# A change to a kernel

A Trainium2 kernel in raw Bass. Each change is traced through the code before it is run; then its result is given, and at the end why.

## The inputs

From the reference program:

~~~python
D_MODEL = 1024
BATCH = 1
SEQ = 512
DEPTH = 1
CHUNK = 64
EPS = 1e-6
ATT_HEADS = 16
ATT_KV_HEADS = 2
HEAD_DIM = 64
ATT_GROUP = ATT_HEADS // ATT_KV_HEADS
ATT_WIDTH = ATT_HEADS * HEAD_DIM
KV_WIDTH = ATT_KV_HEADS * HEAD_DIM
WINDOW = 128
WINDOW_CHUNKS = WINDOW // CHUNK
KEY_BLOCK = (WINDOW_CHUNKS + 1) * CHUNK
ROPE_DIM = HEAD_DIM // 4
ROPE_THETA = 500000.0
SG_BLOCK = 128
SG_GROUPS = 8
SG_WIDTH = 1024
SG_GROUP_WIDTH = SG_WIDTH // SG_GROUPS
N_BRANCHES = 2
IN_SIZES = [ATT_WIDTH, KV_WIDTH, KV_WIDTH, ATT_WIDTH,
            SG_WIDTH, SG_WIDTH, SG_WIDTH,
            N_BRANCHES * D_MODEL]
IN_WIDTH = int(sum(IN_SIZES))
IN_SPLITS = [int(s) for s in np.cumsum(IN_SIZES)[:-1]]
N_META = 16
D_MIX = D_MODEL
D_POOL = D_MIX // 4
POOL_WINDOWS = (2, 4, 8, 16)
POOL_GROUPS = len(POOL_WINDOWS)
POOL_GW = D_POOL // POOL_GROUPS
D_CONV = D_MIX // 4
CONV_K = 31
D_RNN = D_MIX - D_POOL - D_CONV
RG_HEADS = 8
RG_HD = D_RNN // RG_HEADS
RG_CONV_K = 4
RG_C = 8.0
def setup_inputs(seed=0):
    out = dict(first_inputs(seed))
    for name, value in second_inputs(seed + 1).items():
        if name != "x":
            out[name + "_2"] = value
    return out
def setup_inputs(seed=0):
    import zlib
    import numpy as np
    out = dict(_drawn_inputs(seed))
    spreads = {}
    factors = {'b_merge': 23.925,
     'att_sinks': 48.332,
     'sg_ln_g': 8.0,
     'sg_ln_b': 40.453,
     'convb_dw_b_2': 5.869,
     'convb_ln_g_2': 3.67,
     'convb_ln_b_2': 8.0,
     'rg_b_a_2': 62.499,
     'rg_b_x_2': 42.084,
     'sg_b': 3.02}
    for name, (base, spread) in spreads.items():
        noise = np.random.default_rng([zlib.crc32(name.encode()), seed]).standard_normal(out[name].shape)
        drawn = base * np.exp(spread * noise) if base else spread * noise
        out[name] = __import__('jax').numpy.asarray(drawn.astype(out[name].dtype))
    for name, factor in factors.items():
        out[name] = (out[name] * factor).astype(out[name].dtype)
    return out
~~~

## The kernel

This version passes the check below. Parts that the changes do not touch are left out, as marked.

~~~python
import concourse.bass as bass
from concourse import mybir
from contextlib import ExitStack
F32 = mybir.dt.float32
R32 = mybir.dt.float32r
ALU = mybir.AluOpType
ACT = mybir.ActivationFunctionType
AX = mybir.AxisListType
D = 1024
S = 512
NM = 16
SM = S + NM
# ... lines 13 to 45 left out
def build(nc, t):
    with ExitStack() as ctx:
# ... lines 48 to 54 left out
        T = lambda fn, *w, **k: q.op("pe", fn, *w, **k)
        A = lambda fn, *w, **k: q.op("act", fn, *w, **k)
        V = lambda fn, *w, **k: q.op("dve", fn, *w, **k)
# ... lines 58 to 64 left out
        NRAW, NW = 2, 3
        raw = sb("raw", [128, NRAW, 8, 256])
        whi = sb("whi", [128, NW, 8, 128], R32)
        wlo = sb("wlo", [128, NW, 8, 128], R32)
        P = sb("P", [128, 2048])
# ... lines 70 to 77 left out
        ps = ctx.enter_context(nc.psum_tensor("ps", [128, 8, 512], F32))
        F1, F2, F3, F4 = (Fm[:, i, 0:4096].rearrange("p (k n) -> p k n", k=8) for i in range(4))
# ... lines 80 to 85 left out
        g_n, g_f, g_m, g_u, g_l = (vec[:, 8 * i:8 * i + 8] for i in range(5))
# ... lines 87 to 101 left out
        bank_free = [None] * 8
# ... lines 103 to 105 left out
        F3f = F3.rearrange("p k n -> p (k n)")
# ... lines 107 to 112 left out
        def vector_rows():
# ... lines 114 to 139 left out
            got["vec"] = V(lambda e: e.tensor_copy(vec[:, 88:150], ps[:, 6, 128:190]), em)
            bank_free[6] = got["vec"]
# ... lines 142 to 144 left out
        blocks, tiles = [], []
        def cols(nm, r0, c0, n, kk=8, per=2):
            for c in range(n):
                tiles.extend((len(blocks), i, per) for i in range(per))
# ... lines 149 to 165 left out
        cols("w_in_2", 0, 0, 1)
        cols("w_in_2", 0, 768, 2)
        for i in range(2):
            cols("w_out_2", 0, 512 * i, 1, 2, 1)
            cols("w_out_2", 512, 512 * i, 1, 4)
        for i in (1, 0):
            cols("w_out_2", 256, 512 * i, 1, 2, 1)
        for i in range(4):
            cols("w_up_2", 0, 1024 * i, 4)
            cols("w_down_2", 1024 * i, 0, 4)
        d_raw = [dsem(f"d_raw{i}") for i in range(NRAW)]
        d_first = [dsem(f"d_first{i}") for i in range(2)]
        raw_ev, raw_used, hi_ev, lo_ev, w_used = [], [], [], [], []
        first_raw, first_hi, first_lo = [], {}, {}
        fed = [0, 0]
        def raw_block(b):
            _, _, _, kk, per = blocks[b]
            return raw[:, b % NRAW].rearrange("p k n -> p (k n)")[:, 0:1024 * per].rearrange("p (k n) -> p k n", k=kk)
        def load_block():
            b = fed[0]
            nm, r0, c0, kk, per = blocks[b]
            src = t[nm][0][r0:r0 + 128 * kk, c0:c0 + 1024 // kk * per].rearrange("(k p) n -> p k n", p=128)
            used = raw_used[b - NRAW] if b >= NRAW else None
            raw_ev.append(q.dma("sp", raw_block(b), src, d_raw[b % NRAW], used))
            fed[0] += 1
        def load_first(h):
            nm, r0, c0, kk, per = blocks[0]
            src = t[nm][0][r0 + 512 * h:r0 + 512 * h + 512, c0:c0 + 256].rearrange("(k p) n -> p k n", p=128)
            first_raw.append(q.dma("sp", raw_block(0)[:, 4 * h:4 * h + 4], src, d_first[h], *e_x[:h]))
# ... lines 195 to 201 stand in the diff
                                                          f(whi[:, i, cut]), ALU.subtract), eh, signal=(part == 1))
            first_hi[i, h], first_lo[i, h] = eh, el
# ... lines 204 to 215 stand in the diff
                        ps[:, banks[i], :], w[:, i, k], x[:, k], start=(k == 0 and w is whi and x is Hh), stop=last),
                        signal=last)
                    if last:
                        evs[i] = ev
            at[0] = 2
            w_used.extend(evs)
            return evs
        def feed(upto):
            while fed[1] < min(upto, len(tiles)):
                j = fed[1]
                b, i, per = tiles[j]
                while fed[0] < min(b + NRAW, len(blocks)) and fed[0] - NRAW < len(raw_used):
                    load_block()
                s, kk = j % NW, blocks[b][3]
                n = 1024 // kk
                src = raw_block(b)[:, :, i * n:i * n + n]
                used = w_used[j - NW] if j >= NW else None
                eh = A(lambda e, s=s, src=src, kk=kk: e.activation(wtile(whi, s, kk), src, ACT.Copy), raw_ev[b], used)
                hi_ev.append(eh)
                for part in range(4):
                    cut = ((slice(part * kk // 4, (part + 1) * kk // 4), slice(None)) if kk >= 4
                           else (slice(None), slice(part * n // 4, (part + 1) * n // 4)))
                    el = G(lambda e, s=s, src=src, kk=kk, cut=cut: e.tensor_tensor(
                        wtile(wlo, s, kk)[:, *cut], src[:, *cut], f(wtile(whi, s, kk))[:, *cut], ALU.subtract),
                        eh, signal=(part == 3))
                lo_ev.append(el)
                if i == per - 1:
                    raw_used.append(lo_ev[-1])
# ... lines 244 to 278 left out
        def product(groups, xh, xl, kev, ks=range(8), kk=8, first=True, last=True, mid=None, tail=0):
# ... lines 280 to 285 left out
            ks = list(ks)
            order = []
            for part in (ks[:len(ks) - tail], ks[len(ks) - tail:]):
                order += [(k, whi, x) for k in part for x in (xh, xl)] + [(k, wlo, xh) for k in part]
            half_way = (0, len(order) // 2) if len(groups) == 1 else (len(groups) // 2, 0)
            evs = []
            for g, banks in enumerate(groups):
                if first:
                    q.wait("pe", *[bank_free[bk] for bk, _, _ in banks])
                for n, (k, w, x) in enumerate(order):
# ... lines 296 to 301 left out
                    for i, (bk, c0, c1) in enumerate(banks):
                        def mm(e, w=w, x=x, bk=bk, c0=c0, c1=c1, k=k, g=g,
                               st=(first and n == 0), sp=(last and n == len(order) - 1)):
                            wt = wtile(w, s, kk)[:, k % kk, 128 * g:128 * g + 128]
                            return e.matmul(ps[:, bk, 0:c1 - c0], wt, x[:, k, c0:c1], start=st, stop=sp)
                        ev = T(mm, signal=(n == len(order) - 1 and i == len(banks) - 1))
                evs.append(ev)
            w_used.append(ev)
            tick()
            return evs
# ... lines 312 to 332 left out
        raw_ev.append(first_raw[1])
        fed[0] = 1
        q.wait("sp", e_x[1])
        load_block()
        e_rope = load(rope, t["c_rope"], "d_rope")
        e_sink = load(sinkb, sink_src.broadcast_to([128, 16]), "d_sink")
        for i in range(16):
            T(lambda e: e.matmul(ps[:, 2, 0:128], ones[:], ones[:], start=True, stop=True), e_ones, signal=False)
        em = T(lambda e: e.transpose(ps[:, 3, 0:8], rows[0][0:8], ident[0:8, 0:8]), e_gr, e_id)
        e_gn = V(lambda e: e.tensor_copy(g_n, ps[:, 3, 0:8]), em)
        bank_free[3] = e_gn
        hev = []
        def x_turn(k):
            bk = 4 + k % 4
            for i in range(4):
                ev = T(lambda e, i=i: e.transpose(ps[:, bk, 128 * i:128 * i + 128], xn[:, i, 128 * k:128 * k + 128],
                                                  ident[:]), e_x[k // 4], e_id, bank_free[bk], signal=(i == 3))
            return ev
        def x_split(k, ev):
            bk = 4 + k % 4
            eh = A(lambda e: e.activation(Hh[:, k], ps[:, bk, :], ACT.Copy, scale=g_n[:, k:k + 1]), ev, e_gn)
            el = V(lambda e: e.scalar_tensor_tensor(Hl[:, k], ps[:, bk, :], g_n[:, k:k + 1], f(Hh[:, k]), ALU.mult,
                                                    ALU.subtract), eh)
            bank_free[bk] = el
            hh_ev.append(eh)
            hev.append([el])
        hh_ev = []
        parts = P[:, 1024:1072].rearrange("p (t h s) -> p t h s", t=4, h=2)
        means = P[:, 1072:1080].rearrange("p (t s) -> p t s", t=4)
        def row_stats(h):
# ... lines 363 to 372 stand in the diff
        e_r = None
        def second_half():
            nonlocal e_r
            for k in range(4, 8):
                x_split(k, x_turn(k))
                if k < 6:
                    first_part(k - 4, 1)
            hi_ev.extend([None, None])
            lo_ev.extend([first_lo[0, 1], first_lo[1, 1]])
            raw_used.append(first_lo[1, 1])
            fed[1] = 2
            feed(3)
            e0 = row_stats(1)
            for i in range(4):
                ev = V(lambda e, i=i: e.bn_aggr(means[:, i], parts[:, i].rearrange("p h s -> p (h s)")), e0)
            e1 = V(lambda e: e.tensor_tensor(rr, means[:, :, 0], means[:, :, 0], ALU.mult), ev)
            e1 = V(lambda e: e.scalar_tensor_tensor(rr, rr, EPS, means[:, :, 1], ALU.add, ALU.add), e1)
            e_ss.append(e1)
            e2 = V(lambda e: e.reciprocal(rr, rr), e1)
            e_r = A(lambda e: e.activation(rr, rr, ACT.Sqrt), e2)
        def spread(dst, r, bank, e_rr):
            s, fr = new_tmp()
            d4 = tmp[:, s, 0:512].rearrange("p (i n) -> p i n", i=4)
            idb = ident[:].rearrange("p (o n) -> p o n", o=1).broadcast_to([128, 4, 128])
            rb = r.rearrange("p (i o) -> p i o", o=1).broadcast_to([128, 4, 128])
            ed = V(lambda e: e.tensor_tensor(d4, idb, rb, ALU.mult), e_rr, e_id, fr)
            yield
            em = T(lambda e: e.matmul(ps[:, bank, :], ones[:], tmp[:, s, 0:512], start=True, stop=True), ed, e_ones,
# ... lines 401 to 411 left out
        def single(xh, xl, kev, ks=range(8), nb=4, tail=0):
            bk = one_bank(nb)
            return bk, product([[(bk, 0, 512)]], xh, xl, kev, ks, tail=tail)[0]
# ... lines 415 to 422 left out
        def split(dh, dl, src, *w):
            ea = A(lambda e: e.activation(dh, src, ACT.Copy), *w)
# ... lines 425 to 427 left out
        def rotate(bk, em, done):
# ... lines 429 to 432 left out
            eb = V(lambda e: e.tensor_tensor(tmp[:, s, 0:512], ps[:, bk, :], rope[:, 0, :], ALU.mult), em,
                   got["rope"], fr)
            bank_free[bk] = eb
            ea = V(lambda e: e.tensor_tensor(ps[:, pb, :], ps[:, pb, :], rope[:, 1, :], ALU.mult), e0)
            ec = V(lambda e: e.tensor_tensor(tmp[:, s, 0:512], tmp[:, s, 0:512], ps[:, pb, :], ALU.add), ea, eb)
# ... lines 438 to 443 left out
        def k_split(s, er):
            for g in range(2):
                o, x = 64 * g, 64 - 64 * g
                ea = A(lambda e, g=g, o=o: e.activation(kdh[o:o + 64, g], tmp[o:o + 64, s, 0:512], ACT.Copy), er)
# ... lines 448 to 451 left out
                ec = A(lambda e, g=g, o=o, x=x: e.activation(kdh[x:x + 64, g], f(kdh[o:o + 64, g]), ACT.Copy), ea)
                ed = A(lambda e, g=g, o=o, x=x: e.activation(kdl[x:x + 64, g], f(kdl[o:o + 64, g]), ACT.Copy), eb)
# ... lines 454 to 459 left out
        def q_done(k):
            j, e2 = k // 2, k % 2
            def done(s, er):
                q_ev[k] = []
                for b in range(2):
                    o, x, y = 64 * b, 64 - 64 * b, q_at(b)[:, j, :, e2]
                    src = tmp[o:o + 64, s, 0:512].rearrange("p (n c) -> p n c", n=8)
                    ea = A(lambda e, y=y, o=o, src=src: e.activation(y[o:o + 64], src, ACT.Copy), er)
# ... lines 468 to 471 left out
        got = {}
        def v_turn(bk, em):
# ... lines 474 to 482 left out
            got["v"] = V(lambda e: e.tensor_tensor(vv[:, :, :, 64:128], pv, f(vv[:, :, :, 0:64]), ALU.subtract), ea)
            bank_free[6] = got["v"]
        def meta_steps():
            mss = sm[0:16, 24:25]
            e0 = A(lambda e: e.activation(P[0:16, 1024:2048], mt, ACT.Square, accum_out=mss), vs_["meta"])
            e1 = V(lambda e: e.tensor_scalar(mss, mss, 1.0 / D, EPS, ALU.mult, ALU.add), e0)
# ... lines 489 to 496 left out
            e5 = T(lambda e: e.matmul(ps[:, 7, 128:144], ones[0:16, :], md, start=True, stop=True), e4)
            V(lambda e: e.tensor_copy(metaT[:].rearrange("p k n -> p (k n)"), ps[:, 7, 0:128]), e5)
            rm = sm[:, 42:58]
            got["meta"] = V(lambda e: e.tensor_copy(rm, ps[:, 7, 128:144]), e5)
            bank_free[7] = got["meta"]
        def first_factors():
# ... lines 503 to 505 left out
            got["rope"] = V(lambda e: e.tensor_tensor(rope, rope, both, ALU.mult), e_Rb, e_rope)
# ... lines 507 to 530 left out
        e_v = got["v"]
        e_metaT = got["meta"]
        e_vec = got["vec"]
        def before(evs, what, i):
            return evs[(what, i)] if i >= 0 else None
# ... lines 536 to 539 left out
        e_p0 = V(lambda e: e.memset(P[:], 0.0), got["meta"], e_ss[-1])
# ... lines 541 to 577 left out
        def at_exp(i):
# ... lines 579 to 583 left out
            for b in range(2):
                for t in range(2):
                    c0, _, W = span_of(p, t)
                    e5 = A(lambda e, b=b, t=t, c0=c0, W=W: e.activation(
# ... lines 588 to 590 left out
        def at_norm(i):
            u, W = i % 2, 128 if i < 4 else 256
            _, _, es, den, _, rs, rd = at_small(i)
            e7 = V(lambda e: e.tensor_tensor(den, rs, es, ALU.add), st[("e", i)])
# ... lines 595 to 598 left out
        def at_turn(i):
# ... lines 600 to 607 left out
            ea = A(lambda e: e.activation(pth[:, 0:nk], ps[:, 6:6 + nk, :], ACT.Copy), ev, before(st, "pv", i - 1))
# ... lines 609 to 611 left out
        def at_pv(i):
# ... lines 613 to 626 left out
            ea = A(lambda e: e.activation(o2, ps[64:128, 3, :], ACT.Copy), ev, fr)
            half_sum = []
            for b in (1, 0):
                x = slice(256 * b, 256 * b + 256)
                half_sum.append(V(lambda e, b=b, x=x: e.tensor_tensor(
                    ps[64 * b:64 * b + 64, 3, x], ps[0:64, 3, x], tmp[0:64, s, x], ALU.add), ea))
            release(s, half_sum[1])
            for n, b in enumerate((1, 0)):
# ... lines 635 to 656 left out
        for dst, evs in ((F3, vs_ev), (F4, u_ev)):
            for k in range(8):
                bk, em = h_product(3)
                evs.append(scaled(dst[:, k], bk, RB, em, *q_ev[7], e_vec))
        aev = []
        for k in range(8):
# ... lines 663 to 669 left out
            for buf, evs in ((F3, vs_ev), (F4, u_ev)):
                evs[k] = A(lambda e, k=k, buf=buf: e.activation(buf[:, k], buf[:, k], ACT.Gelu), evs[k])
# ... lines 672 to 704 left out
        def sg_block(i):
            for k in range(8):
                ev = T(lambda e, k=k: e.transpose(ps[:, 4 + k // 4, 128 * (k % 4):128 * (k % 4) + 128],
                                                  F3[:, k, 128 * i:128 * i + 128], ident[:]),
# ... lines 709 to 717 left out
            e3 = V(lambda e: e.tensor_scalar(mv[:, 1:2], mv[:, 1:2], EPS, None, ALU.add), e2)
            e4 = V(lambda e: e.reciprocal(mv[:, 1:2], mv[:, 1:2]), e3)
            yield
            e5 = A(lambda e: e.activation(mv[:, 1:2], mv[:, 1:2], ACT.Sqrt), e4)
            e6 = V(lambda e: e.tensor_scalar(vn, vb, mv[:, 0:1], mv[:, 1:2], ALU.subtract, ALU.mult), e5,
# ... lines 723 to 726 left out
            e8 = V(lambda e: e.tensor_tensor(vn, vn, bbc, ALU.add), e7)
# ... lines 728 to 730 left out
            for g in range(8):
                c = slice(128 * g, 128 * g + 128)
                o = slice(128 * (g % 4), 128 * (g % 4) + 128)
                for n, (a, b) in enumerate(((vnh, wth), (vnh, wtl), (vnl, wth))):
# ... lines 735 to 740 left out
            e1 = V(lambda e: e.tensor_tensor(t1, mixed, bsb, ALU.add), ev, before(sg, "u", i - 1))
# ... lines 742 to 785 left out
        def small_weights():
            e0 = V(lambda e: e.memset(P[:, 0:1280], 0.0), sg[("u", 3)])
            sem = dsem("d_sw")
            for a, nm in enumerate(("rg_w_a_2", "rg_w_x_2")):
# ... lines 790 to 798 left out
            got["sw"] = split(sh, sl, smallw, ev, sg[("m", 3)])
# ... lines 800 to 804 left out
        for n in range(8):
            _, e1 = gate(8 + n, F3[:, n], sg["turned"])
# ... lines 807 to 809 left out
        e_sw = got["sw"]
        xt_ev = []
        def x_again():
            for k in range(8):
# ... lines 814 to 818 left out
                ec = A(lambda e, k=k, bk=bk: e.activation(F4[:, k], ps[:, bk, :], ACT.Copy), ev, aev[k][0])
# ... lines 820 to 822 left out
        def decay():
# ... lines 824 to 827 left out
            e3 = V(lambda e: e.tensor_scalar(a[2], a[1], 2.0, None, ALU.add), e2)
            e4 = V(lambda e: e.reciprocal(a[2], a[2]), e3)
            e5 = V(lambda e: e.tensor_tensor(a[1], a[1], a[2], ALU.mult), e4)
            e6 = V(lambda e: e.tensor_tensor(a[2], a[1], a[1], ALU.mult), e5)
            ev = V(lambda e: e.tensor_scalar(a[3], a[2], 1.0 / 17, 1.0 / 15, ALU.mult, ALU.add), e6)
            for d in (13, 11, 9, 7, 5, 3, 1):
                ev = V(lambda e: e.tensor_tensor(a[3], a[3], a[2], ALU.mult), ev)
                ev = V(lambda e, d=d: e.tensor_scalar(a[3], a[3], 1.0 / d, None, ALU.add), ev)
            ev = V(lambda e: e.tensor_tensor(a[3], a[3], a[1], ALU.mult), ev)
            e7 = V(lambda e: e.tensor_scalar(a[0], a[0], 0.0, None, ALU.max), e1)
            ev = V(lambda e: e.scalar_tensor_tensor(a[3], a[3], 2.0, a[0], ALU.mult, ALU.add), ev, e7)
# ... lines 839 to 843 left out
        for n in range(8):
            bk, em = single(A8h, A8l, aev)
            s, fr = new_tmp()
            e0 = scaled(tmp[:, s, 0:512], bk, F3[:, n], em, gs_ev[n], fr)
            e1 = V(lambda e, s=s, n=n: e.tensor_tensor(F1[:, n], F1[:, n], tmp[:, s, 0:512], ALU.add), e0, y_ev[n])
# ... lines 849 to 852 left out
        e_fm = V(lambda e: e.tensor_tensor(fm, g_f, g_m, ALU.mult), e_vec)
# ... lines 854 to 859 left out
        sq = [P[:, 512 * i:512 * i + 512] for i in range(4)]
# ... lines 861 to 863 left out
        e_gf2 = V(lambda e: e.tensor_tensor(gf2, g_f, g_f, ALU.mult), e_vec)
        def square_sum(src, n, weighted, *w):
            dst = sq[n % 2] if n else sq[2]
            free = sq_free[n % 2] if n else acc_ev
            ea = A(lambda e: e.activation(dst, src, ACT.Square), *free, *w)
            if n:
                acc_ev[0] = V(lambda e: e.tensor_tensor(sq[2], sq[2], dst, ALU.add), ea, acc_ev[0])
            else:
                acc_ev[0] = ea
            if weighted and n == 0:
                acc_ev[1] = V(lambda e: e.tensor_scalar(sq[3], dst, gf2[:, 0:1], None, ALU.mult), ea, e_gf2,
                              acc_ev[1])
            elif weighted:
                acc_ev[1] = V(lambda e: e.scalar_tensor_tensor(sq[3], dst, gf2[:, n:n + 1], sq[3], ALU.mult,
                                                               ALU.add), ea, acc_ev[1])
# ... lines 879 to 882 left out
            sums = ((0, sq[2], acc_ev[0]),) + (((4, sq[3], acc_ev[1]),) if weighted else ())
# ... lines 884 to 891 left out
            got["ss"] = em
        u2ev = []
        x1_ev = []
        for n in range(8):
            bk, em = single(Hh, Hl, yev)
            e0 = V(lambda e, bk=bk, n=n: e.tensor_tensor(F3[:, n], ps[:, bk, :], F4[:, n], ALU.add), em, xt_ev[n],
                   e_sgo)
            bank_free[bk] = e0
            x1_ev.append(e0)
            e1 = V(lambda e, n=n: e.tensor_scalar(AMh[:, n, 16:SM], F3[:, n], fm[:, n:n + 1], None, ALU.mult),
                   e0, e_fm, e_sgo)
            e2 = V(lambda e, n=n: e.scalar_tensor_tensor(AMl[:, n, 16:SM], F3[:, n], fm[:, n:n + 1],
                                                         f(AMh[:, n, 16:SM]), ALU.mult, ALU.subtract), e1)
            u2ev.append([e2, e_mc])
            last_sum = square_sum(F3[:, n], n, True, e0)
# ... lines 907 to 913 left out
        def pair_scaled(out, b, em, *w):
            src = ps[:, b:b + 2, 0:264]
            ev = V(lambda e: e.tensor_tensor(half(out), src, half(Rb[:]), ALU.mult), em, got["R2"], *w)
# ... lines 917 to 920 left out
        cxp = A14[:, 1084:3208].rearrange("p (c n) -> p c n", c=4)
# ... lines 922 to 931 left out
        e_f4 = x1_ev[7]
# ... lines 933 to 937 left out
        cg_ev, hs_ev, w_ev, cgm = [None] * 4, [None] * 4, {}, [None] * 4
        def cx(c, b, em):
            cx_ev.append(pair_scaled(cxp[:, c, 3:531], b, em, z1, e_f1, e_f2))
            xc_ev.append(A(lambda e: e.activation(xc[:, c], cxp[:, c, 0:SM], ACT.Identity, scale=rw[:, c, 0:1],
                                                  bias=rc_b[:, c:c + 1]), cx_ev[c], e_f4))
        def rg_conv(c):
            for k in range(1, 4):
                xc_ev[c] = V(lambda e, k=k: e.scalar_tensor_tensor(xc[:, c], cxp[:, c, k:k + SM], rw[:, c, k:k + 1],
                                                                   xc[:, c], ALU.mult, ALU.add), xc_ev[c])
        def rg_high(c):
            hi_x.append(A(lambda e: e.activation(gin[c][0], xc[:, c], ACT.Copy), xc_ev[c], e_wo))
        def rg_low(c):
            lo_x.append(V(lambda e: e.tensor_tensor(gin[c][1], xc[:, c], f(gin[c][0]), ALU.subtract), hi_x[c], e_wo))
        def rg_gate(c, a):
            xh, xl = gin[c]
            for n, (m, x) in enumerate(((sh, xh), (sh, xl), (sl, xh))):
# ... lines 954 to 959 left out
            w_ev[c, a] = bank_free[4] = bank_free[5] = A(lambda e: e.activation(
                half(w), ps[:, 4:6, 0:264], ACT.Sigmoid, bias=(b_a, b_x)[a][:, c:c + 1]), em,
                got["ss"], e_f4, *([hs_ev[c - 2]] if c > 1 else []))
        def rg_exps(c0):
            for c in (c0, c0 + 1):
                w = w_set[c % 2]
                w_ev[c, 2] = A(lambda e, c=c, w=w: e.activation(w[2], w[0], ACT.Tanh, scale=c8p[:, c:c + 1]),
                               w_ev[c, 0], e_c8, *([hs_ev[c - 2]] if c > 1 else []))
            for c in (c0, c0 + 1):
                w = w_set[c % 2]
                w_ev[c, 0] = A(lambda e, c=c, w=w: e.activation(w[0], w[0], ACT.Exp, scale=c8n[:, c:c + 1]),
                               w_ev[c, 2])
            for c in (c0, c0 + 1):
                w = w_set[c % 2]
                w_ev[c, 3] = A(lambda e, c=c, w=w: e.activation(cxp[:, c, 0:SM], w[0], ACT.Square), w_ev[c, 0],
                               xc_ev[c])
        def rg_input(c):
            w = w_set[c % 2]
            w_ev[c, 1] = V(lambda e: e.tensor_tensor(w[1], w[1], xc[:, c], ALU.mult), w_ev[c, 1])
        def rg_root(c0):
            for c in (c0, c0 + 1):
                w = w_set[c % 2]
                w_ev[c, 2] = V(lambda e, c=c, w=w: e.scalar_tensor_tensor(w[2], cxp[:, c, 0:SM], 1.0, w[2], ALU.add,
                                                                          ALU.mult), w_ev[c, 3], w_ev[c, 2])
            for c in (c0, c0 + 1):
                w = w_set[c % 2]
                w_ev[c, 2] = A(lambda e, w=w: e.activation(w[2], w[2], ACT.Sqrt), w_ev[c, 2])
        def rg_scan(c):
            w = w_set[c % 2]
            e7 = V(lambda e: e.tensor_tensor(w[1], w[1], w[2], ALU.mult), w_ev[c, 2], w_ev[c, 1])
            hs_ev[c] = V(lambda e: e.tensor_tensor_scan(xc[:, c], w[0], w[1], 0.0, ALU.mult, ALU.add), e7,
                         w_ev[c, 0])
        def rescale(n0, n1):
# ... lines 993 to 998 stand in the diff
        def sgt_times(c, e0):
            sg_ev2.append(V(lambda e: e.tensor_tensor(sgt[:, c], sgt[:, c], Rb[:], ALU.mult), e0))
        N_DVE = (22, 20)
        tap_at, tap_ev = [0, 0], [None, None]
        side_at, side_ev, side_to = list(N_DVE), [None, None], [None, None]
        def conv_input(c, b, em):
            ev = V(lambda e: e.tensor_tensor(half(ub[:, c, 14:542]), ps[:, b:b + 2, 0:264], half(sgt[:, c]),
                                             ALU.mult), em, sg_ev2[c], z0)
            bank_free[b] = bank_free[b + 1] = ev
            ub_ev.append(ev)
            tap_at[c] = 1
            tap_ev[c] = A(lambda e: e.activation(ps[:, 6 + c, :], ub[:, c, 0:512], ACT.Identity, scale=cw[:, c, 0:1],
                                                 bias=cb_b[:, c:c + 1]), ev, bank_free[6 + c])
        def taps(n, cs=(0, 1)):
            for _ in range(n):
                for c in cs:
                    k = tap_at[c]
                    if k == N_DVE[c]:
                        continue
                    tap_at[c] += 1
                    acc = ps[:, 6 + c, :]
                    tap_ev[c] = V(lambda e, c=c, k=k, acc=acc: e.scalar_tensor_tensor(
                        acc, ub[:, c, k:k + 512], cw[:, c, k:k + 1], acc, ALU.mult, ALU.add), tap_ev[c])
        def side_tap(c):
            k = side_at[c]
            side_at[c] += 1
            x = ub[:, c, k:k + 512]
            s, fr = new_tmp()
            dst = tmp[:, s, 0:512]
            ea = A(lambda e: e.activation(dst, x, ACT.Copy, scale=cw[:, c, k:k + 1]), ub_ev[c], fr)
            if k == N_DVE[c]:
                side_to[c], side_ev[c] = s, ea
                return
            acc = tmp[:, side_to[c], 0:512]
            side_ev[c] = G(lambda e: e.tensor_tensor(acc, acc, dst, ALU.add), ea, side_ev[c])
            release(s, side_ev[c])
# ... lines 1035 to 1041 left out
        def cg_hi(cs):
# ... lines 1043 to 1045 left out
            for c in cs:
                cg_ev[c] = A(lambda e, c=c: e.activation(Hh[:, 4 + c], at_cg(c), ACT.Copy), cgm[c], e_wo)
# ... lines 1048 to 1060 left out
        def pool_mix(c):
# ... lines 1062 to 1066 left out
            for n, d in enumerate(steps):
                dst = bufs[n % 2]
                if d == steps[-1]:
                    e0 = V(lambda e, src=src, dst=dst, d=d: e.scalar_tensor_tensor(
                        dst[:, 16:SM], src[:, 16 - d:SM - d], p_on, src[:, 16:SM], ALU.mult, ALU.add), e0, f2, e_pm)
                else:
                    e0 = V(lambda e, src=src, dst=dst, d=d, lo=lo: e.tensor_tensor(
                        dst[:, lo:SM], src[:, lo:SM], src[:, lo - d:SM - d], ALU.add), e0, f1, f2)
# ... lines 1075 to 1080 left out
        def pool_high(c, e3):
            return A(lambda e: e.activation(Hh[:, c], pl[:, c, 16:SM], ACT.Copy), e3, e_wo)
        def pool_low(c, ea):
            return V(lambda e: e.tensor_tensor(Hl[:, c], pl[:, c, 16:SM], f(Hh[:, c]), ALU.subtract), ea, e_wo)
        def pool_out(c, es):
            bk = 4 + c
            for n, (w, x) in enumerate(((sh, Hh), (sh, Hl), (sl, Hh))):
                em = T(lambda e, w=w, x=x, n=n: e.matmul(
                    ps[:, bk, :], w[:, 1024 + 128 * c:1152 + 128 * c], x[:, c], start=(n == 0), stop=(n == 2)),
                    es, e_sw, bank_free[bk], signal=(n == 2))
            return A(lambda e: e.activation(Hh[:, c], ps[:, bk, :], ACT.Copy, scale=psc[:, c:c + 1]), em)
        def pool_out_low(c, e5):
            bk = 4 + c
            bank_free[bk] = V(lambda e: e.scalar_tensor_tensor(Hl[:, c], ps[:, bk, :], psc[:, c:c + 1], f(Hh[:, c]),
                                                               ALU.mult, ALU.subtract), e5)
            y2[c] = [bank_free[bk]]
        def conv_merge():
# ... lines 1098 to 1100 left out
            for c, (i, fr) in enumerate(((i1, f1), (i2, f2))):
                ev.append(V(lambda e, c=c: e.tensor_tensor(cv[:, c], ps[:, 6 + c, :], tmp[:, side_to[c], 0:512],
                                                           ALU.add), tap_ev[c], side_ev[c]))
# ... lines 1104 to 1106 left out
            e1 = V(lambda e: e.tensor_tensor(tmp[:, i3, 0:512], cv[:, 0], cv[:, 1], ALU.add), ev[0], ev[1], f3)
            e2 = V(lambda e: e.tensor_tensor(tmp[:, i1, 0:512], tmp[:, i1, 0:512], tmp[:, i2, 0:512], ALU.add),
# ... lines 1109 to 1119 left out
        def conv_factors(em):
            mu, va = sm[:, 184:188], sm[:, 188:192]
            m2 = sm[:, 192:196]
            V(lambda e: e.tensor_scalar(va, ss8[:, 4:8], 1.0 / 256, EPS, ALU.mult, ALU.add), em)
# ... lines 1124 to 1128 left out
            e5 = A(lambda e: e.activation(va, va, ACT.Sqrt), e4)
            sp = [spread(None, r, bk, er) for r, bk, er in ((mu, 4, e1), (va, 5, e5))]
# ... lines 1131 to 1150 left out
                    for w, x in ((ph, Hh), (ph, Hl), (pll, Hh)):
                        n += 1
                        em = T(lambda e, w=w, x=x, c=c, n=n, m=m, bk=bk: e.matmul(
                            ps[:, bk, :], w[:, c, 128 * m:128 * m + 128], x[:, 2 + c], start=(n == 1), stop=(n == 6)),
                            ev[0], ev[1], e_sw, bank_free[bk], signal=(n == 6))
            for m in range(2):
                y2[2 + m] = [split(Hh[:, 2 + m], Hl[:, 2 + m], ps[:, 4 + m, :], em)]
                bank_free[4 + m] = y2[2 + m][0]
        def table(fn):
            A(lambda e: e.activation(sm[:, 107:108], ones[:, 0:1], fn), e_ones)
        def row_factors():
            ended(last_sum)
            e_s = got["ss"]
            v1 = sm[:, 130:138]
            rc = sm[:, 138:146]
            e1 = V(lambda e: e.tensor_scalar(v1[:, 0:4], ss8[:, 0:4], 1.0 / D, EPS, ALU.mult, ALU.add), e_s)
            e2 = V(lambda e: e.reciprocal(rc[:, 0:4], v1[:, 0:4]), e1)
            e3 = V(lambda e: e.tensor_tensor(v1[:, 4:8], ss8[:, 4:8], rc[:, 0:4], ALU.mult), e2)
            bank_free[7] = e3
            e4 = V(lambda e: e.tensor_scalar(v1[:, 4:8], v1[:, 4:8], 1.0 / D, EPS, ALU.mult, ALU.add), e3)
            e5 = V(lambda e: e.reciprocal(v1[:, 4:8], v1[:, 4:8]), e4)
            e6 = V(lambda e: e.tensor_tensor(rc[:, 4:8], v1[:, 4:8], rc[:, 0:4], ALU.mult), e5)
            e7 = A(lambda e: e.activation(rc, rc, ACT.Sqrt), e6)
            got["sp"] = spread(Rb[:, 16:SM], rc[:, 4:8], 6, e7), spread(None, rc[:, 0:4], 7, e7)
            for g in got["sp"]:
                next(g)
            table(ACT.Sigmoid)
        def row_spreads():
            e_r2 = ended(got["sp"][0])
# ... lines 1180 to 1185 stand in the diff
            yield
            soon.append([2, row_spreads])
            yield
            sgt_times(0, got["s0"])
# ... lines 1190 to 1202 stand in the diff
            taps(1, (0,))
            rg_low(0)
# ... lines 1205 to 1210 stand in the diff
            taps(1, (0,))
            rg_conv(1)
            yield
            rg_gate(0, 1)
            rg_high(1)
# ... lines 1216 to 1234 stand in the diff
            rg_root(0)
            table(ACT.Sigmoid)
            yield
            taps(2, (0,))
# ... lines 1239 to 1274 stand in the diff
            ea = pool_high(0, e3)
            es = pool_low(0, ea)
            yield
            rg_gate(3, 1)
# ... lines 1279 to 1285 stand in the diff
            table(ACT.Gelu_apprx_tanh)
            yield
            scale_cg(0)
# ... lines 1289 to 1344 stand in the diff
            def second_sum():
# ... lines 1346 to 1351 stand in the diff
            yield
            conv_mix(got["cn"])
        z0 = V(lambda e: e.memset(ub[:, :, 0:14], 0.0), e_f1)
        z1 = V(lambda e: e.memset(cxp[:, :, 0:3], 0.0), e_f1)
        mix = mixers()
        step = lambda: next(mix, None)
        cg_mm = []
        for i in range(8):
            made.append(pair_product(mid=step, tail=1 if i == 0 else 0))
            step()
        for i in range(2):
            made.append(pair_product(mid=step))
            step()
        order4 = (2, 3, 0, 1) if max(bank_age[0:2]) > max(bank_age[2:4]) else (0, 1, 2, 3)
        for c in range(4):
            cg_mm.append(product([[(order4[c], 16, SM)]], AMh, AMl, u2ev, mid=step)[0])
            taken(order4[c])
            step()
# ... lines 1370 to 1380 stand in the diff
            for g in range(2):
                rec_mm.extend(product([[(order4[2 * g], 0, 512)], [(order4[2 * g + 1], 0, 512)]], Hh, Hl, y2,
                                      range(4, 8), 4, first=False, last=(h == 0), mid=step))
                step()
        for _ in mix:
            pass
        late_k = (4, 5, 6, 7, 0, 1, 2, 3)
        for h in (1, 0):
            evs = product([[(bk, 0, 512)] for bk in order4], Hh, Hl, y2, (2, 3), 2, first=(h == 0))
            ea = []
            for i in range(5):
                m = 4 * h + i
                if i < 4:
                    bk = order4[i]
                    e0 = V(lambda e, bk=bk, m=m: e.tensor_tensor(F3[:, m], ps[:, bk, :], F3[:, m], ALU.add), evs[i],
                           x1_ev[m])
                    bank_free[bk] = e0
                    taken(bk)
                    hm_ev[m] = e0
                    ea.append(A(lambda e, m=m: e.activation(A8h[:, m], F3[:, m], ACT.Copy, scale=g_u[:, m:m + 1]),
                                e0, e_in2))
                if i:
                    u3ev[m - 1] = [V(lambda e, m=m - 1: e.scalar_tensor_tensor(
                        A8l[:, m], F3[:, m], g_u[:, m:m + 1], f(A8h[:, m]), ALU.mult, ALU.subtract), ea[i - 1])]
        e_hout = w_used[-1]
        def factors(dst):
            v = sm[:, 146:150]
            e1 = V(lambda e: e.tensor_scalar(v, ss8[:, 0:4], 1.0 / D, EPS, ALU.mult, ALU.add), got["ss"])
# ... lines 1409 to 1416 left out
        def mlp_factors():
            for n, m in enumerate(late_k):
                g = square_sum(F3[:, m], n, False, hm_ev[m], hs_ev[3])
# ... lines 1420 to 1425 left out
            got["R3"] = yield from spread(RB, R3, 6, factors(R3))
        def turn(n, ev):
            s, fr = new_tmp()
            eg = V(lambda e: e.tensor_scalar(tmp[:, s, 0:512], F3[:, n], g_l[:, n:n + 1], None, ALU.mult), ev, fr)
# ... lines 1430 to 1436 left out
            ec = A(lambda e: e.activation(OT[:, :, 128 * n:128 * n + 128],
                                          ps[:, tb, :].rearrange("p (t c) -> p t c", t=4), ACT.Copy), et)
# ... lines 1439 to 1441 left out
        for part in range(4):
# ... lines 1443 to 1445 left out
            for n in range(8):
                waiting.append(single(A8h, A8l, u3ev, late_k, nb=nb))
                while waiting and len(acts) < (min(8, 2 * (n - 2)) if part == 0 and n < 7 else n + 1):
# ... lines 1449 to 1451 left out
                    e0 = scaled(tmp[:, s, 0:512], bk, RB, em, got["R3"], fr)
# ... lines 1453 to 1457 left out
            for n in range(8 if part < 3 else 6):
                bk, em = single(Hh, Hl, acts, nb=nb, tail=1 if n == 0 else 0)
                ev = V(lambda e, bk=bk, n=n: e.tensor_tensor(F3[:, n], ps[:, bk, :], F3[:, n], ALU.add), em, hm_ev[n],
                       u3ev[n][0], got["ss"])
                bank_free[bk] = ev
                hm_ev[n] = ev
                if part == 3:
                    start(square_sum(F3[:, n], n, False, ev))
# ... lines 1466 to 1475 left out
        def half_product(n, h):
# ... lines 1477 to 1479 left out
            order = [(k, whi, x) for k in range(8) for x in (Hh, Hl)] + [(k, wlo, Hh) for k in range(8)]
            for i, (k, w, x) in enumerate(order):
# ... lines 1482 to 1486 left out
        def half_turn(n, h, bk, em):
            c = slice(256 * h, 256 * h + 256)
            ev = V(lambda e: e.tensor_tensor(F3[:, n, c], ps[:, bk, 0:256], F3[:, n, c], ALU.add), em, hm_ev[n],
                   u3ev[n][0], got["ss"])
            bank_free[bk] = ev
            dst = sq[n % 2][:, c]
            ea = A(lambda e: e.activation(dst, F3[:, n, c], ACT.Square), ev, row_acc[h])
            s, fr = new_tmp()
            eg = V(lambda e: e.tensor_scalar(tmp[:, s, 0:256], F3[:, n, c], g_l[:, n:n + 1], None, ALU.mult), ev, fr)
            if n < 7:
                row_acc[h] = V(lambda e: e.tensor_tensor(sq[2][:, c], sq[2][:, c], dst, ALU.add), ea, row_acc[h])
# ... lines 1498 to 1506 left out
            bank_free[tb] = A(lambda e: e.activation(OT[:, 2 * h:2 * h + 2, 128 * n:128 * n + 128],
                                                     ps[:, tb, 0:256].rearrange("p (t c) -> p t c", t=2), ACT.Copy),
                              et)
            row_ot[h].append(bank_free[tb])
        def half_sums(h):
            for src, es, first in ((sq[2], row_acc[h], True), (sq[1], last_sq[h], False)):
# ... lines 1513 to 1518 left out
        def half_factors(h, em):
            v, r = sm[:, 146 + 2 * h:148 + 2 * h], R4[:, 2 * h:2 * h + 2]
            e1 = V(lambda e: e.tensor_scalar(v, ss8[:, 2 * h:2 * h + 2], 1.0 / D, EPS, ALU.mult, ALU.add), em)
# ... lines 1522 to 1524 left out
        def half_out(h, er):
            for i in (2 * h, 2 * h + 1):
                cuts = [(V, 0, 1024)] if h == 0 or i == 2 else [(V, 0, 512), (A, 512, 1024)]
                evs = []
                for eng, c0, c1 in cuts:
                    o = OT[:, i, c0:c1]
                    if eng is V:
                        evs.append(V(lambda e, i=i, o=o: e.tensor_scalar(o, o, R4[:, i:i + 1], None, ALU.mult), er,
                                     *row_ot[h]))
                    else:
                        evs.append(A(lambda e, i=i, o=o: e.activation(o, o, ACT.Copy, scale=R4[:, i:i + 1]), er,
                                     *row_ot[h]))
                e_out = q.dma("sp", out_v[:, i, :], OT[:, i, :], d_out, *evs)
# ... lines 1538 to 1561 left out
        assert at[0] == len(tiles)
# ... lines 1563 to 1620 left out
~~~

## The check

Each version is built for the chip and then run in the instruction-level simulator with its race detector on. The run must end, and the outputs must be finite and agree with the reference within bounds. A version can fail by a data race, a semaphore race, a deadlock, NaN or inf, wrong values, a read of memory that it has not written, or a refusal by the build. The simulator fills memory that was never written with NaN and refuses most reads of bytes that still belong to an earlier tile. The race detector takes semaphore waits and drains, with what follows from them, as order. Queue order serves between TensorE's matmuls and transposes, except in the row-tile case below; on another engine it does not order a compute instruction's write after an earlier compute instruction's read, whatever the distance. It also counts as data races, when nothing orders them, two engines on one PSUM bank and 32-partition quadrant, reads included; two matmuls from different row tiles of one tiling mode into one bank and quadrant; and two Pool instructions in which different Q7 cores both read or both write the same 16 partitions, the cores being counted from each operand's start partition. A wait on an engine's compute instruction covers its earlier compute instructions. Most reads of SBUF or PSUM bytes last written under another tensor's name are refused, padding included.

## Change 1, to the kernel above

~~~diff
--- before.py
+++ after.py
@@ -195,7 +195,10 @@
         def first_part(i, h):
             ks = slice(4 * h, 4 * h + 4)
             src = raw_block(0)[:, ks, 128 * i:128 * i + 128]
-            eh = A(lambda e: e.activation(whi[:, i, ks], src, ACT.Copy), first_raw[h])
+            if (i, h) == (1, 0):
+                eh = V(lambda e: e.tensor_copy(whi[:, i, ks], src), first_raw[h])
+            else:
+                eh = A(lambda e: e.activation(whi[:, i, ks], src, ACT.Copy), first_raw[h])
             for part in range(2):
                 cut = slice(4 * h + 2 * part, 4 * h + 2 * part + 2)
                 el = G(lambda e, cut=cut: e.tensor_tensor(wlo[:, i, cut], raw_block(0)[:, cut, 128 * i:128 * i + 128],
@@ -204,12 +207,12 @@
         def first_products(banks):
             evs = [None, None]
             for h in range(2):
-                if h:
-                    second_half()
                 ks = range(4 * h, 4 * h + 4)
                 order = [(i, k, whi, x) for k in ks for i in range(2) for x in (Hh, Hl)]
                 order += [(i, k, wlo, Hh) for i in range(2) for k in ks]
-                for i, k, w, x in order:
+                for n, (i, k, w, x) in enumerate(order):
+                    if (h, n) == (0, 16):
+                        second_half()
                     last = w is wlo and k == 7
                     q.wait("pe", (first_lo if w is wlo else first_hi)[i, h], (hev[k][0] if x is Hl else hh_ev[k]))
                     ev = T(lambda e, i=i, k=k, w=w, x=x, last=last: e.matmul(
@@ -363,10 +366,11 @@
             for i in range(4):
                 ev = V(lambda e, i=i: e.bn_stats(parts[:, i, h], xn[:, i, 512 * h:512 * h + 512]), e_x[h])
             return ev
+        first_part(1, 0)
         for k in range(4):
             x_split(k, x_turn(k))
-            if k < 2:
-                first_part(k, 0)
+            if k == 0:
+                first_part(0, 0)
         row_stats(0)
         rr = sm[:, 20:24]
         e_ss = []
@@ -993,6 +997,11 @@
             for n in range(n0, n1):
                 bank_free[7] = x1_ev[n] = V(lambda e, n=n: e.scalar_tensor_tensor(
                     F3[:, n], F3[:, n], g_f[:, n:n + 1], ps[:, 7, :], ALU.mult, ALU.mult), got["R1"], x1_ev[n])
+        R1s = sq[3]
+        def rescale_late(*tiles):
+            for n in tiles:
+                x1_ev[n] = V(lambda e, n=n: e.scalar_tensor_tensor(
+                    F3[:, n], F3[:, n], g_f[:, n:n + 1], R1s, ALU.mult, ALU.mult), got["R1s"], x1_ev[n])
         def sgt_scaled(c, b, em):
             e0 = pair_scaled(sgt[:, c], b, em)
             return A(lambda e: e.activation(sgt[:, c], sgt[:, c], ACT.Sigmoid), e0)
@@ -1180,6 +1189,7 @@
             got["R2"] = V(lambda e: e.tensor_copy(Rb[:, 0:16], sm[:, 42:58]), e_metaT, e_r2)
             got["s0"] = sgt_scaled(0, *made[0])
             got["R1"] = ended(got["sp"][1])
+            got["R1s"] = A(lambda e: e.activation(R1s, ps[:, 7, :], ACT.Copy), got["R1"], got["ss"])
         def mixers():
             next(last_sum)
             soon.append([4, row_factors])
@@ -1190,13 +1200,15 @@
             rescale(0, 3)
             yield
             conv_input(0, *made[1])
-            rescale(3, 5)
-            taps(2, (0,))
-            yield
+            rescale(3, 4)
+            taps(3, (0,))
+            yield
+            side_tap(0)
             side_tap(0)
             taps(3, (0,))
             yield
             cx(0, *made[2])
+            side_tap(0)
             taps(1, (0,))
             rg_conv(0)
             rg_high(0)
@@ -1205,6 +1217,8 @@
             side_tap(0)
             yield
             side_tap(0)
+            side_tap(0)
+            taps(1, (0,))
             yield
             cx(1, *made[3])
             rg_gate(0, 0)
@@ -1216,19 +1230,19 @@
             taps(1, (0,))
             rg_low(1)
             side_tap(0)
-            rescale(5, 6)
             yield
             rg_gate(1, 0)
             s1 = sgt_scaled(1, *made[4])
             rg_input(0)
-            rescale(6, 8)
+            taps(1, (0,))
             sgt_times(1, s1)
+            side_tap(0)
             yield
             rg_gate(1, 1)
-            taps(3, (0,))
+            taps(4, (0,))
             rg_exps(0)
             rg_input(1)
-            taps(1, (0,))
+            side_tap(0)
             yield
             conv_input(1, *made[5])
             taps(2, (0,))
@@ -1239,36 +1253,31 @@
             rg_scan(0)
             yield
             cx(2, *made[6])
-            side_tap(0)
-            side_tap(0)
-            taps(1, (0,))
+            side_tap(1)
+            side_tap(1)
+            taps(1)
             rg_conv(2)
             rg_high(2)
-            taps(1, (0,))
+            taps(1, (1,))
             rg_low(2)
             yield
-            side_tap(0)
             side_tap(1)
             yield
             cx(3, *made[7])
-            side_tap(0)
-            taps(1, (0,))
+            taps(1, (1,))
             rg_conv(3)
             yield
             rg_gate(2, 0)
             rg_high(3)
-            taps(1, (0,))
+            taps(1, (1,))
             rg_low(3)
             rg_scan(1)
-            side_tap(1)
             yield
             rg_gate(2, 1)
             pool_in(0, *made[8])
-            side_tap(0)
             rg_input(2)
             yield
             e3 = pool_mix(0)
-            side_tap(1)
             yield
             rg_gate(3, 0)
             pool_in(1, *made[9])
@@ -1279,7 +1288,6 @@
             rg_exps(2)
             rg_input(3)
             e3 = pool_mix(1)
-            side_tap(1)
             ea = pool_high(1, e3)
             rg_root(2)
             es1 = pool_low(1, ea)
@@ -1289,56 +1297,57 @@
             gelus((0,))
             yield
             e5 = pool_out(0, es)
-            side_tap(1)
             rg_scan(2)
             pool_out_low(0, e5)
             yield
-            e5 = pool_out(1, es1)
             scale_cg(1)
             gelus((1,))
             side_tap(1)
             cg_hi((0,))
             rg_scan(3)
-            pool_out_low(1, e5)
             cg_lo((0,))
             yield
             cg_hi((1,))
             side_tap(1)
             cg_lo((1,))
             yield
+            e5 = pool_out(1, es1)
             scale_cg(2)
             gelus((2,))
-            taps(1)
+            pool_out_low(1, e5)
             cg_hi((2,))
             side_tap(1)
             cg_lo((2,))
             yield
             side_tap(1)
-            taps(1)
+            taps(1, (1,))
             yield
             scale_cg(3)
             gelus((3,))
-            taps(1)
+            taps(1, (1,))
             cg_hi((3,))
-            taps(1)
+            taps(1, (1,))
             cg_lo((3,))
             yield
             side_tap(1)
-            taps(3)
+            taps(3, (1,))
             yield
             side_tap(1)
-            taps(3)
-            yield
-            taps(3)
-            yield
-            x1_add((0, 1), rec_mm)
-            taps(3)
-            yield
-            taps(3)
-            yield
-            x1_add((2, 3), rec_mm)
+            taps(3, (1,))
+            yield
+            side_tap(1)
+            taps(3, (1,))
+            yield
+            x1_keep((0, 1), rec_mm)
+            side_tap(1)
+            taps(3, (1,))
+            yield
+            taps(3, (1,))
+            yield
+            x1_keep((2, 3), rec_mm)
             taps(31)
             sums = conv_merge()
+            rescale_late(4, 5, 6)
             yield
             yield
             conv_sum(*sums[0])
@@ -1346,6 +1355,8 @@
                 got["cf"] = conv_factors(conv_sum(*sums[1]))
             def norm():
                 got["cn"] = conv_norm(got["cf"])
+                rescale_late(7)
+                x1_add(0, 1, 2, 3)
             soon.extend([[4, second_sum], [10, norm]])
             yield
             yield
@@ -1370,11 +1381,16 @@
         e_in2 = w_used[-1]
         u3ev, hm_ev = [None] * 8, [None] * 8
         rec_mm = []
-        def x1_add(tiles, evs):
+        half_ev = [None] * 4
+        def x1_keep(tiles, evs):
             for m in tiles:
                 bk = order4[m]
-                x1_ev[m] = bank_free[bk] = V(lambda e, bk=bk, m=m: e.tensor_tensor(
-                    F3[:, m], ps[:, bk, :], F3[:, m], ALU.add), evs[m], x1_ev[m])
+                half_ev[m] = bank_free[bk] = A(lambda e, bk=bk, m=m: e.activation(
+                    cxp[:, m, 0:512], ps[:, bk, :], ACT.Copy), evs[m], w_ev[m, 2])
+        def x1_add(*tiles):
+            for m in tiles:
+                x1_ev[m] = V(lambda e, m=m: e.tensor_tensor(F3[:, m], F3[:, m], cxp[:, m, 0:512], ALU.add),
+                             half_ev[m], x1_ev[m])
         for h in range(2):
             product([[(bk, 0, 512)] for bk in order4], Hh, Hl, y2, (0, 1), 2, last=False, mid=step)
             step()
~~~

### Trace

1. The hunks in order.
- `first_part`: the high copy for `(i, h) == (1, 0)` becomes a VectorE `tensor_copy` into `whi[:, 1, 0:4]` (R32).
- `first_products`: `second_half()` moves from the start of h=1 to n=16 of h=0; banks 4 to 7.
- `first_part(1, 0)` is issued before the `x_split` loop.
- New `R1s = sq[3]`, which is `P[:, 1536:2048]`, and `rescale_late`.
- `row_spreads`: a new ScalarE copy `ps[:, 7, :]` to `R1s`.
- `mixers`: `rescale` shrinks to tiles 0 to 3; `taps` and `side_tap` are redistributed; `pool_out(1)` moves later; `x1_add` becomes `x1_keep`; `rescale_late(4, 5, 6)` follows `conv_merge`.
- `norm`: adds `rescale_late(7)` and `x1_add(0, 1, 2, 3)`.
- `x1_keep` copies banks `order4[m]` into `cxp[:, m, 0:512]` on ScalarE; `x1_add` adds them into `F3` on VectorE.

2. VectorE write of `whi`. Is an R32 destination legal there? `scalar_tensor_tensor(Hl[:, k], ...)` and `tensor_scalar(AMh[...], ...)` show VectorE writing matmul operands that are read back through `f(...)`; both operands here are in SBUF. The copy waits on `first_raw[0]`, the GpSimd subtraction waits on `eh`, and TensorE waits on `first_hi[1, 0]`. How VectorE rounds to R32 the Trainium skill does not say; `wlo` is `raw` minus whatever `whi` holds, so the pair still sums to the weight.

3. The move of `second_half()`. For h=0, `order` has 4·2·2 = 16 `whi` entries (n=0 to 15) and 8 `wlo` entries (n=16 to 23). The remaining eight wait on `first_lo[i, 0]` and `hh_ev[0..3]`, all made before. For h=1, `hev[4..7]` and `first_hi[i, 1]` now exist earlier. The transposes go to banks `4 + k % 4` and wait on `bank_free[bk]`. The value of `banks` is in lines left out. `feed(3)` for j=2 uses slot 2 with `used = None`, so it needs no `w_used` entry. No cycle appears: `x_split` waits only on transposes, which wait on `e_x[1]` and earlier VectorE work.

4. Tap counts. With `N_DVE = (22, 20)` and 31 taps, channel 0 needs 9 side taps and channel 1 needs 11. The diff removes four `side_tap(0)` and adds six, but one added line sits where `side_tap(0)` lines were re-aligned, so the hunks are counted singly. Added: +1, +1, +1, +1, +1, which is five, not six. Removed: 2, 1, 1, 1, which is five. Net zero. For `side_tap(1)`: added 2, 1, 1 = 4; removed 1, 1, 1, 1 = 4. Net zero. `taps` stops at `N_DVE[c]` and `taps(31)` fills the rest, so every tap is applied once.

5. First use of channel 1. The first `side_tap(1)` and `taps(1)` now follow `cx(2, ...)`, after `conv_input(1, ...)`, so `ub_ev[1]` and `tap_ev[1]` are set. This closes.

6. The destination `R1s`. The last earlier accesses to `sq[3]` are the VectorE accumulations in `square_sum` and the read behind `got["ss"]`; the copy waits on `got["ss"]`, which follows the last accumulation through `acc_ev[1]`. The readers in `rescale_late` wait on `got["R1s"]`. The destination side is ordered, under the same tensor name `P`.

7. The source of that copy. `A(... e.activation(R1s, ps[:, 7, :], ACT.Copy), got["R1"], got["ss"])` reads bank 7 on all 128 partitions, on ScalarE. `rescale` reads the same bank on VectorE: `scalar_tensor_tensor(F3[:, n], F3[:, n], g_f[...], ps[:, 7, :], ...)` with waits `got["R1"], x1_ev[n]`. Are the two engines' reads ordered? The Trainium skill, "PSUM — Partial Sum Buffer", states that two engines on one bank and quadrant collide even when both only read, and the check counts such a pair as a data race.

8. From the copy to `rescale(0, 3)`. The issue order is: `sgt_scaled(0)` with its Sigmoid `got["s0"]` on ScalarE, then the spread's matmul `got["R1"]`, then the copy on ScalarE. In `mixers`, `sgt_times(0, got["s0"])` comes next on VectorE and waits on `s0`, which is earlier than the copy in ScalarE's queue, so it covers nothing of the copy. `rescale(0, 3)` follows directly. For n=0 it waits on `got["R1"]`, a TensorE event, and `x1_ev[0]`, the VectorE add from the output product loop, long before. For n=1 and n=2 the waits are of the same kind. No wait names `got["R1s"]` or a later ScalarE event.

9. From `rescale` to the copy. The copy's two waits are both events made before any `rescale` instruction is issued, so neither can follow it. Both readers are released by the same matmul, `got["R1"]`. The body of `spread` after the matmul is left out; for `dst=None` the printed `row_spreads` adds no wait either way. On the printed lines ScalarE and VectorE read bank 7 with nothing between them. Before the change VectorE was the only reader of that result.

10. The later writer of bank 7. `conv_input(1)` writes `ps[:, 7, :]` on ScalarE after `ev` and `bank_free[7]`, which is now `x1_ev[3]`. The VectorE side is covered. `ev` waits on `sg_ev2[1]`, which waits on the Sigmoid `s1`, a ScalarE instruction later than the copy, so the copy is complete by then.

11. `x1_keep`. It overwrites `cxp[:, m, 0:512]` after `evs[m]` and `w_ev[m, 2]`. The last value of `w_ev[m, 2]` is the Sqrt, which waited on the VectorE read of `cxp[:, m, 0:SM]` in `rg_root`; that read waited on the Square write. Ordered. `bank_free[bk]` is set to the copy, so the next product into that bank waits for it. `x1_add` waits on `half_ev[m]`. Whether `cxp` is reused by the convolution's later stages depends on lines left out.

12. Values. Tiles 0 to 3 are rescaled early and receive the partial product in `norm`, which `soon` runs later. The closing loop takes h=1 first (m=4 to 7) and reads `x1_ev[m]` when issued. Tiles 4 to 6 are rescaled before it. Whether `norm` runs before the add for m=7 depends on the tick count, in lines left out. The move of `pool_out(1)` keeps `es1`, `e_sw` and `bank_free[5]` as waits.

13. Weighing. The fault in steps 7 to 9 rests on printed waits alone and holds on every schedule, since the detector judges order by semaphore waits and drains, with what follows from them, and none joins the copy with `rescale(0, 3)`. It arises at the start of the mixers, ahead of the open points in steps 11 and 12. The forecast is a data race, a PSUM bank conflict on bank 7 between the ScalarE copy into `R1s` and the VectorE reads in `rescale`.

Verdict before the run: it fails with a data race (chance of passing: 8 in 100).

### Result

The version failed with a data race.

~~~text
PsumBankConflict: PSUM bank conflict (core 0): DVE READ(ps) and the earlier Activation READ(ps) both use PSUM bank 7, partitions 0-31, and nothing orders them: the earlier instruction is Activation instruction #336 and engine DVE is only synchronized with Activation instructions through #335.
Prior Instruction I-869 : ACT Activation wait:S[s_pe]>=165 out=[dt.float32@P_set+1536:[[2048, 128], [1, 512]]] in=[dt.float32@ps_set+3584:[[4096, 128], [1, 512]], 0, 1, 0] func=ActivationFunctionType.Copy  update:S[s_act]++1
Current Instruction I-2321 : DVE TensorScalarPtr wait:S[s_pe]>=165 out=[dt.float32@Fm_set+8448:[[16896, 128], [1, 512]]] in=[dt.float32@Fm_set+8448:[[16896, 128], [1, 512]], dt.float32@vec_set+8:[[160, 128], [1, 1]], dt.float32@ps_set+3584:[[4096, 128], [1, 512]]] op0=AluOpType.mult reverse0=False op1=AluOpType.mult reverse1=False apply_transpose=False is_tensor_scalar_addr=False is_scalar_tensor_tensor=True is_tensor_tensor_scan=False negate_second_output=False  update:S[s_dve]++1
~~~

## Trying a fix

Steps 7 to 9 found this fault. I-869 is the bank 7 copy into `R1s`, Activation instruction #336; I-2321 is `rescale` for n=0. Both wait only on `s_pe` 165, and DVE knows Activation through #335. `rescale` must also wait on `got["R1s"]`.

~~~diff
--- before.py
+++ after.py
@@ -997,5 +997,6 @@
             for n in range(n0, n1):
                 bank_free[7] = x1_ev[n] = V(lambda e, n=n: e.scalar_tensor_tensor(
-                    F3[:, n], F3[:, n], g_f[:, n:n + 1], ps[:, 7, :], ALU.mult, ALU.mult), got["R1"], x1_ev[n])
+                    F3[:, n], F3[:, n], g_f[:, n:n + 1], ps[:, 7, :], ALU.mult, ALU.mult), got["R1"], got["R1s"],
+                    x1_ev[n])
         R1s = sq[3]
         def rescale_late(*tiles):
~~~

Every `rescale` read of bank 7 now follows the ScalarE copy, and `bank_free[7]` then covers both readers. `row_spreads` sets `got["R1s"]` before the mixers call `rescale`. The copy waits on nothing that `rescale` makes, so no cycle appears. A second fault may be hidden: other users of `P[:, 1536:2048]` or of `cxp` could stand in left-out lines and clash with `R1s` or `x1_keep`. That keeps the chance below certainty. Chance of passing: 77 in 100.

The patched version passed the check.

The run confirms that the added wait cures the conflict. Since the copy itself waits on `got["R1"]`, the kept wait is redundant and adds no order. All of the change stays; only the overlap of the copy with the VectorE reads is given up. The clashes over `P` and `cxp` that the forecast feared did not show in this check. The patched version was not run on a chip, and no run tested the other hunks alone.

## Why change 1 failed

The rule that decides the case is in the Trainium skill, "PSUM — Partial Sum Buffer": two engines may not access one bank and quadrant at once, reads against reads included. In the passing kernel `rescale` had the same waits, but no ScalarE read of that result existed. On a chip (not run), the same page says overlapping reads raise `PSUM_COLLISION` and return wrong data.

The trace in hindsight. Steps 7 to 9 decided it. Step 4 opens with a false tally, four `side_tap(0)` removed and six added, with a re-aligned line that the diff does not show. Its second count is the right one and holds on recount: five `side_tap(0)` added and five removed, four and four for `side_tap(1)`. Step 2 is loose on one point: the printed lines read `AMh` back through `f(...)`, but not `Hl`. Step 3 says that `x_split` waits only on transposes, but its ScalarE copy also waits on `e_gn`, and the transposes also wait on `e_id`; both events are made earlier, so no cycle follows. None of these slips touches the verdict. Steps 3, 9, 11 and 12 rested in part on left-out lines, so "rests on printed waits alone" in step 13 claims too much, and step 2 left the R32 rounding open. The message settles step 9: `spread` adds no ordering between the two reads. The patched version differs from the failing one only in the wait added to `rescale`, so in the simulator the doubts on `banks`, the VectorE write of `whi`, reuse of `cxp` and the tick of `norm` were harmless.

To carry over. When a change adds an access by one engine to a PSUM bank and quadrant that another engine also accesses, reads included, check that waits or drains, or what follows from them, order the two accesses themselves; both waiting on the same matmul orders neither against the other.
